# A change to a kernel

A Trainium2 kernel in raw Bass. Each change is traced through the code before it is run; then its result is given, and at the end why.

## The inputs

From the reference program:

~~~python
D_MODEL = 1024
BATCH = 1
SEQ = 256
DEPTH = 2
MEM_LEN = 256
MIX_WIDTH = D_MODEL
HG_WIDTH = MIX_WIDTH // 2
HG_HEADS = 4
HG_DK = HG_WIDTH // HG_HEADS
HG_DV = HG_WIDTH // HG_HEADS
HG_CHUNK = 64
ATT_WIDTH = MIX_WIDTH - HG_WIDTH
ATT_HEADS = 8
ATT_DH = ATT_WIDTH // ATT_HEADS
DILATED_PATTERNS = ((128, 1), (512, 4), (2048, 16))
ROPE_THETA = 10000.0
X_HEADS = 4
X_DH = D_MODEL // X_HEADS
N_GROUPS = 4
EXPERTS_PER_GROUP = 4
N_EXPERTS = N_GROUPS * EXPERTS_PER_GROUP
TOP_K_IN_GROUP = 2
EXPERT_FF = 512
NORM_EPS = 1e-6
IN_PROJ_WIDTH = 4 * HG_WIDTH + 3 * ATT_WIDTH
IN_SPLITS = (HG_WIDTH, 2 * HG_WIDTH, 3 * HG_WIDTH, 4 * HG_WIDTH,
             4 * HG_WIDTH + ATT_WIDTH, 4 * HG_WIDTH + 2 * ATT_WIDTH)
kernel_name = 'hybrid_hgrn2_dilated_attn_hmoe'
F32 = jnp.float32
_drawn_inputs = setup_inputs
def setup_inputs(seed: int = 0) -> dict:
    key = jax.random.key(seed)
    ks = jax.random.split(key, 24)
    def w(k, shape, fan_in):
        return jax.random.normal(k, shape, F32) * (fan_in ** -0.5)
    def gain(k, shape):
        return 1.0 + 0.02 * jax.random.normal(k, shape, F32)
    return {
        'x': jax.random.normal(ks[0], (BATCH, SEQ, D_MODEL), F32),
        'mem': jax.random.normal(ks[1], (BATCH, MEM_LEN, D_MODEL), F32),
        'positions': (jnp.arange(SEQ, dtype=jnp.int32)[None, :]
                      + jax.random.randint(ks[2], (BATCH, 1), 0, 4096, dtype=jnp.int32)),
        'norm_mix': gain(ks[3], (DEPTH, D_MODEL)),
        'w_in': w(ks[4], (DEPTH, D_MODEL, IN_PROJ_WIDTH), D_MODEL),
        'hg_lower_bounds': 1.0 + 0.1 * jax.random.normal(ks[5], (DEPTH, HG_WIDTH), F32),
        'hg_out_norm': gain(ks[6], (DEPTH, HG_WIDTH)),
        'w_out': w(ks[7], (DEPTH, MIX_WIDTH, D_MODEL), MIX_WIDTH),
        'norm_cross': gain(ks[8], (DEPTH, D_MODEL)),
        'norm_mem': gain(ks[9], (DEPTH, D_MODEL)),
        'wq_x': w(ks[10], (DEPTH, D_MODEL, D_MODEL), D_MODEL),
        'wkv_x': w(ks[11], (DEPTH, D_MODEL, 2 * D_MODEL), D_MODEL),
        'wo_x': w(ks[12], (DEPTH, D_MODEL, D_MODEL), D_MODEL),
        'norm_ffn': gain(ks[13], (DEPTH, D_MODEL)),
        'w_router_group': w(ks[14], (DEPTH, D_MODEL, N_GROUPS), D_MODEL),
        'w_router_expert': w(ks[15], (DEPTH, D_MODEL, N_EXPERTS), D_MODEL),
        'w_gate': w(ks[16], (DEPTH, N_EXPERTS, D_MODEL, EXPERT_FF), D_MODEL),
        'w_up': w(ks[17], (DEPTH, N_EXPERTS, D_MODEL, EXPERT_FF), D_MODEL),
        'w_down': w(ks[18], (DEPTH, N_EXPERTS, EXPERT_FF, D_MODEL), EXPERT_FF),
        'norm_final': gain(ks[19], (D_MODEL,)),
    }
def setup_inputs(seed=0):
    import zlib
    import numpy as np
    out = dict(_drawn_inputs(seed))
    spreads = {}
    factors = {'norm_cross': 4.041, 'norm_mem': 3.051, 'norm_final': 2.844}
    for name, (base, spread) in spreads.items():
        noise = np.random.default_rng([zlib.crc32(name.encode()), seed]).standard_normal(out[name].shape)
        drawn = base * np.exp(spread * noise) if base else spread * noise
        out[name] = __import__('jax').numpy.asarray(drawn.astype(out[name].dtype))
    for name, factor in factors.items():
        out[name] = (out[name] * factor).astype(out[name].dtype)
    return out
~~~

## The kernel

This version passes the check below. Parts that the changes do not touch are left out, as marked.

~~~python
import math
from contextlib import ExitStack
import numpy as np
import concourse.bass as bass
from concourse import mybir
P = 128
ALU = mybir.AluOpType
ACT = mybir.ActivationFunctionType
F32 = mybir.dt.float32
I32 = mybir.dt.int32
BF16 = mybir.dt.bfloat16
AX = mybir.AxisListType.X
D = 1024
# ... lines 14 to 18 left out
ATT_HEADS = 8
# ... lines 20 to 25 left out
W = 512
NEG = -1.0e30
EPS = 1e-6
ROPE_THETA = 10000.0
SLOTS = 7
# ... lines 31 to 40 stand in the diff
FIRST_SEVENTHS = [("m1", "A"), ("m2", "D")]
BETWEEN = [[("m6", "D"), ("m5", "D")], [("m7", "D"), ("m3", "D")], [("hg0", "D")], [("hg1", "D")],
           [("aq0", "D")], [("aq1", "D")], [("ak0", "D")], [("ak1", "D")]]
def job_list():
    quarters = [(m, c) for m in range(M) for c in range(2)]
    jobs = [(f"t1_{m}{c}", "D") for m, c in quarters]
    jobs += [("h_1", "A"), ("h_5", "A"), ("h_6", "A"), ("h_2", "D"), ("h_3", "D"), ("h_7", "D"), ("h_4", "A")]
    jobs += FIRST_SEVENTHS
    for j, some in enumerate(BETWEEN):
        jobs += some + [(f"lev{j}_{m}", "D") for m in range(M)]
    jobs += [("m4", "D")] + [(f"{name}{m}", "A") for name in ("qT", "kT") for m in range(M)]
    jobs += [("cross", "D")]
    jobs += [(f"hp{m}", "D") for m in range(M)]
    jobs += [(f"s{k}", "D") for k in range(6)] + [(f"t2_{m}", "A") for m in range(M)]
    jobs += [(f"et{k}", "DA"[k % 2]) for k in range(6)]
    jobs += [("ap0", "D"), ("ap1", "A")]
    jobs += [(f"wo{n}{m}", "D") for m in range(M) for n in range(2)]
# ... lines 58 to 66 stand in the diff
NJ = len(JOBS)
EMPTIER = dict(JOBS)
# ... lines 69 to 76 stand in the diff
        begun.add(name)
        bank_of[name], before[name] = free.pop(0)
    for name in NAMES + more:
        for early, at in OPENED_AT.items():
            if at == name:
                begin(early)
        if name in more:
            free.sort(key=lambda bank: bank[0] in FIRST_ROWS)
        if name in ONTO:
            bank_of[name], before[name] = bank_of[ONTO[name]], ONTO[name]
        elif name not in begun:
            begin(name)
        if name not in ONTO.values():
            free.append((bank_of[name], name))
# ... lines 91 to 97 stand in the diff
    for layer in range(DEPTH):
        units = UNITS[KV_UNITS if layer else 0:]
# ... lines 100 to 114 stand in the diff
        had.append((layer, key))
    return places
PLACES = unit_places()
# ... lines 118 to 124 left out
DENSE_JOBS = 20
# ... lines 126 to 129 left out
def put_off(layer, p):
    return p + 1 < PAIRS and (layer + 1 < DEPTH or p < PAIRS // 2)
def in_parts(layer, p):
    return layer + 1 < DEPTH and put_off(layer, p)
def rows_first(layer, p):
    return not put_off(layer, p - 1) if p else layer + 1 < DEPTH
def routed_counts(layer):
# ... lines 137 to 149 left out
class Chain:
    def __init__(self, eng, sem, base=0):
        self.eng, self.sem, self.base, self.n = eng, sem, base, 0
    def link(self, ins):
        self.n += 1
        ins.then_inc(self.sem, 1)
        self.eng.wait_ge(self.sem, self.base + self.n)
def trunk(nc, x_in, mem_in, pos_in, inv_in, gains_in, og_in, w_mix, w_router, w_experts, nf_in, out):
    ctx = ExitStack()
    with ctx:
        def sb(name, shape, dt=F32):
            return ctx.enter_context(nc.sbuf_tensor(name, shape, dt))
        def sem(name):
            return ctx.enter_context(nc.semaphore(name))
        ring = sb("ring", [P, SLOTS, 4096])
# ... lines 165 to 174 left out
        av = late[:, 3 * M * W:].rearrange("p (m n) -> p m n", m=M)
        work = sb("work", [P, 4, HG_HEADS * T])
        S = late[:, 2 * M * W:3 * M * W].rearrange("p (m a t) -> p m a t", m=M, a=HG_HEADS)
        PT = sb("PT", [P, 3, ATT_HEADS, P])
# ... lines 179 to 195 left out
        before = sb("before", [P, P], BF16)
# ... lines 197 to 223 left out
        banks = [ctx.enter_context(nc.psum_tensor(f"bank{i}", [P, W], F32)) for i in range(8)]
        loaded = [[sem(f"loaded{s}_{half}") for half in range(2)] for s in range(SLOTS + 4)]
# ... lines 226 to 242 left out
        empt = {"A": sem("emptied_by_scalar"), "D": sem("emptied_by_vector")}
# ... lines 244 to 247 left out
        f_exp, h_weight_sum = sem("f_exp"), sem("h_weight_sum")
# ... lines 249 to 254 stand in the diff
        rot_done = sem("rot_done")
# ... lines 256 to 296 left out
        def bank(name):
            return banks[BANK[name]]
        def wait_job(eng, L, name):
            eng.wait_ge(job_done, L * NJ + NAMES.index(name) + 1)
        def wait_emptied(eng, L, name):
            who = EMPTIER[name]
            eng.wait_ge(empt[who], L * EMPTIED[who] + NTH[name])
        def slot_view(slot):
            if slot < SLOTS:
                return ring[:, slot, :]
            return {LATE: late[:, :], KEYS: keys[:, :, :, :].rearrange("p a c t -> p (a c t)"), WORK: E, SPARE: both[:, :]}[slot]
        def unit(name, L=0):
            return slot_view(PLACES[L, name][0]).rearrange("p (c n) -> p c n", c=C)
        def wait_loaded(eng, L, key, half):
            slot, nth, _ = PLACES[L, key]
            eng.wait_ge(loaded[slot][half], 16 * nth)
        def wait_free(eng, L, key, half=1):
            slot, _, had = PLACES[L, key]
            if had is None or slot >= SLOTS and had[0] != L:
                if slot >= SLOTS:
                    wait_job(eng, L, {LATE: "ap1", KEYS: "sx11", WORK: "pt11", SPARE: "px3"}[slot])
                return
            l, old = had
            if isinstance(old, tuple):
                first = (3 * PAIRS + 1) * l + 1
                eng.wait_ge(slots_read, first + (0 if half == 0 and old in ((0, 0), (0, 1)) else 3 * old[0] + old[1] // 2 + 1))
            elif old in UNITS[:KV_UNITS]:
                eng.wait_ge(kv_done, 2 * UNITS.index(old) + 2)
            else:
                wait_job(eng, l, LAST_USE[old])
        def later(view, j):
            h = 1 << (j - 1)
            return view.rearrange("p (b u i) -> p b u i", u=2, i=h)[:, :, 1, :]
        def shares_to(k):
# ... lines 331 to 337 left out
        for j in range(1, 7):
            tots.append(TOT[:, :, off:off + (T >> j)])
            off += T >> j
        def token_sums(i):
            return xs[:, :, :].rearrange("p m (i c t) -> p (m i) c t", c=4, t=P)[:, i, :, :]
        def rows_block(m, k):
            return hT[:, 4 * k:4 * k + 4, m * P:(m + 1) * P]
        def weight_block(L, name, k):
            return unit(name, L)[:, 4 * k:4 * k + 4, :]
        def q_block(L, m, n):
            return QxT[:, 4 * n:4 * n + 4, m * P:(m + 1) * P]
        def q_found(name):
            return bank(name)[:, :].rearrange("p (n t) -> p n t", t=P)
# ... lines 351 to 402 left out
        def either_way(eng, L, routed, dense, routed_first=None, routed_last=None, dense_first=None, dense_last=None):
            eng.wait_ge(flag_done, L + 1)
# ... lines 405 to 421 left out
        def _(sp):
            for m in range(M):
                sp.dma_start(E[:, m * D:(m + 1) * D], mem_in[m * P:(m + 1) * P, :]).then_inc(mem_loaded[m], 16)
            def load_half(slot, src, half):
                n = C * W // 2
                sp.dma_start(slot_view(slot)[:, half * n:(half + 1) * n], src[:, half * n:(half + 1) * n]).then_inc(loaded[slot][half], 16)
# ... lines 428 to 430 left out
            for L in range(DEPTH):
                for u, name in enumerate(UNITS):
# ... lines 433 to 437 left out
                    slot = PLACES[L, name][0]
# ... lines 439 to 441 left out
                for i, key in enumerate(EXPERT_UNITS):
                    slot, _, had = PLACES[L, key]
                    if had == (L, (0, 0)):
                        for half in range(2):
                            for two in EXPERT_UNITS[i:i + 2]:
                                wait_free(sp, L, two, half)
# ... lines 448 to 450 left out
                    elif last(L) and key[0] >= PAIRS // 2:
                        if key[1] % 2:
                            continue
                        two = EXPERT_UNITS[i:i + 2]
# ... lines 455 to 471 left out
        def _(pe):
            def wait_unit(L, name):
                for half in range(2):
                    wait_loaded(pe, L, name, half)
# ... lines 476 to 527 left out
            def layers_from(L, sums_read=None):
                if L == 0:
                    for j in range(7):
                        if j == 4:
                            pe.wait_ge(mem_kept, 4)
                        kv_job(j, banks[j], unit(UNITS[j // 2]), hT, parts=lambda half: wait_loaded(pe, L, UNITS[j // 2], half))
# ... lines 534 to 551 left out
                def h_seventh(name):
                    rows_at, sums_at, weights, weights_at = {
# ... lines 554 to 557 left out
                    if name in ("h_1", "h_2"):
                        wait_loaded(pe, L, "hq", int(name[2]) - 1)
# ... lines 560 to 564 left out
                    if sums_at:
                        pe.wait_ge(token_sum, 4 * L + sums_at)
                    if weights_at:
                        pe.wait_ge(h_weight_sum, 4 * L + weights_at)
# ... lines 569 to 579 left out
                def seventh(name):
                    rows_at, sums_at, weights, weights_at = {
# ... lines 582 to 587 left out
                    if name == "m3":
                        wait_unit(L, "av")
                    if sums_at:
                        pe.wait_ge(token_sum, 4 * L + sums_at)
                    if weights_at:
                        pe.wait_ge(weight_sum, 7 * L + weights_at)
# ... lines 594 to 599 left out
                for j, some in enumerate(BETWEEN):
# ... lines 601 to 605 left out
                    if j == 0:
                        pe.wait_ge(f_done, 2 * L + 2)
                        wait_emptied(pe, L, "h_4")
# ... lines 609 to 670 left out
                def shares_T(k):
# ... lines 672 to 674 left out
                    else:
                        jb, h0 = k % 2, 4 * (k // 4)
# ... lines 677 to 714 left out
                for g in range(2):
                    wait_emptied(pe, L, f"et{4 * g}")
                    wait_emptied(pe, L, f"et{(3, 5)[g]}")
                    if g == 0:
                        wait_emptied(pe, L, "et2")
# ... lines 720 to 728 left out
                def q_seventh(name):
                    rows_at, sums_at, weights, weights_at = {
# ... lines 731 to 734 left out
                    if name in ("q_1", "q_2"):
                        wait_loaded(pe, L, "q1", int(name[2]) - 1)
                        wait_emptied(pe, L, f"t3_0{int(name[2]) - 1}")
                    if sums_at:
                        pe.wait_ge(q_token_sum, 4 * L + sums_at)
                    if weights_at:
                        pe.wait_ge(q_weight_sum, 4 * L + weights_at)
# ... lines 742 to 754 left out
                def memory_scores(g, m, ready):
                    wait_emptied(pe, L, ready)
# ... lines 757 to 763 left out
                def memory_weights(g):
                    pe.wait_ge(px_scaled, 4 * L + 2 * g + 2)
                    for jb in range(2):
                        transposes(L, f"pt{g}{jb}", [Px[:, m, 2 * g + i, jb * P:(jb + 1) * P] for i in range(2) for m in range(M)])
                def memory_values(g):
                    wait_emptied(pe, L, f"pt{g}1")
                    for h in (2 * g, 2 * g + 1):
                        b = open_bank(L, f"px{h}")
                        for half in range(2):
                            n = h * T + half * P
                            for jb in range(2):
                                last = nc.tensor.matmul(b[:, half * T:(half + 1) * T], Vx[:, jb, n:n + P],
                                                        PTx[:, jb, h, :, :].rearrange("p m t -> p (m t)"), start=(jb == 0), stop=(jb == 1))
                        close(last)
                memory_scores(0, 1, "q_7")
                memory_scores(0, 0, "q_3")
                q_seventh("q_4")
                memory_scores(1, 0, "q_2")
                memory_weights(0)
                memory_scores(1, 1, "q_4")
# ... lines 784 to 811 stand in the diff
                    if m == 0:
                        pe.wait_ge(router_loaded, 16 * (L + 1))
                    b = open_bank(L, f"rt{m}")
                    for c in range(C):
                        if c % 4 == 0:
                            wait_emptied(pe, L, f"t5_{m}{c // 4}")
                        for i in range(2):
                            part = slice(HALF * i, HALF * (i + 1))
# ... lines 820 to 839 stand in the diff
                        last = nc.tensor.matmul(b[:, k * P:(k + 1) * P], xs[:, m, (4 * c2 + k) * P:(4 * c2 + k + 1) * P], hot[:, m, :],
                                                start=(m == 0 and k == 0), stop=(m == 1 and k == 3), skip_group_check=True)
                    return last
                def router_kv(i, chunks=range(C)):
                    if L + 1 < DEPTH:
                        name = f"router_kv{i}"
                        if chunks[0] == 0:
                            wait_emptied(pe, L, BANK_BEFORE[name])
                        if i == 0:
# ... lines 849 to 855 stand in the diff
                    if L + 1 == DEPTH:
# ... lines 857 to 872 left out
                def fill(p, s, quarters=range(4)):
                    for q in quarters:
                        if L + 1 == DEPTH and p + 1 == PAIRS and s >= 2:
                            pe.wait_ge(last_loaded[s - 2][q], 16)
                        elif q % 2 == 0:
# ... lines 878 to 926 left out
                def turned(p):
# ... lines 928 to 935 left out
                    for half in range(2):
                        pe.wait_ge(r_act[L], 2 * p + 1 + half)
# ... lines 938 to 1024 left out
        def _(act):
# ... lines 1026 to 1047 left out
            act.wait_ge(trig_arg, 1)
            nc.scalar.activation(cosT[:, :, :], cosT[:, :, :], ACT.Sin)
# ... lines 1050 to 1057 stand in the diff
                unused = hT[:, :, :].rearrange("p c t -> p (c t)") if l + 1 == DEPTH else rot
                for m in range(M):
# ... lines 1060 to 1065 left out
            for L in range(DEPTH):
                act.wait_ge(y_done, 2 * L)
                with nc.allow_non_contiguous_dma(reason="one row to all partitions"):
                    act.dma_start(og[:, :], og_in[L:L + 1, :].rearrange("l n -> (l n)").partition_broadcast(P)).then_inc(og_loaded, 16)
                def empty(name, dst, func=ACT.Copy, scale=1.0, view=None):
                    wait_job(act, L, name)
                    src = bank(name)[:, :] if view is None else view
                    nc.scalar.activation(dst, src, func, scale=scale).then_inc(empt["A"], 1)
                def halves(name):
                    return bank(name)[:, :].rearrange("p (a t) -> p a t", a=2)
                def empty_kv(l, j, b):
                    act.wait_ge(kv_done, 8 * l + j + 1)
                    if j < 4:
                        dst, src = KT[:, 2 * j:2 * j + 2, :], b[:, :].rearrange("p (a t) -> p a t", a=2)
                    else:
                        dst, src = Vx[:, j % 2, ((j - 4) // 2) * W:((j - 4) // 2 + 1) * W], b[:, :]
                    nc.scalar.activation(dst, src, ACT.Copy).then_inc(kv_emptied, 1)
# ... lines 1083 to 1106 left out
                for m in range(M):
                    wait_job(act, L, f"hg{m}")
                    nc.scalar.activation(gg[:, m, :], bank(f"hg{m}")[:, :], ACT.Exp, scale=-1.0).then_inc(gate_exp, 1)
# ... lines 1110 to 1113 left out
                for m in range(M):
                    wait_job(act, L, f"hp{m}")
                    nc.scalar.activation(rot[:, m * W:(m + 1) * W], bank(f"hp{m}")[:, :], ACT.Square).then_inc(hsq_done, 1)
# ... lines 1117 to 1128 left out
                for k in (1, 3, 5):
                    empty(f"et{k}", shares_to(k), view=bank(f"et{k}")[:, :].rearrange("p (h t) -> p h t", t=P))
# ... lines 1131 to 1133 left out
                else:
                    with nc.allow_non_contiguous_dma(reason="one row to all partitions"):
                        act.dma_start(final_gain, nf_in.partition_broadcast(P)).then_inc(nf_loaded, 16)
                squares(6 * L + 2, ("wo10", "wo11"))
                act.wait_ge(hms_done, 2 * L + 2)
                for name, m, n in (("q_1", 0, 1), ("q_6", 0, 0), ("q_5", 1, 0)):
                    empty(name, q_block(L, m, n), view=q_found(name))
                for k, (g, m) in enumerate(SX_ORDER):
                    if k == 2:
                        empty("q_4", q_block(L, 1, 1), view=q_found("q_4"))
                    act.wait_ge(xmax_done, 4 * L + k + 1)
                    for i in range(2):
                        h = 2 * g + i
                        last = nc.scalar.activation(Px[:, m, h, :], bank(f"sx{g}{m}")[:, i * T:(i + 1) * T], ACT.Exp,
                                                    bias=xmx[:, m, h:h + 1], scale=X_DH ** -0.5, accum_out=xden[:, m, h:h + 1])
# ... lines 1149 to 1155 stand in the diff
                                                scale=rstd[:, m:m + 1], accum_out=gsum[:, m:m + 1])
                last.then_inc(lexp_done, 1)
# ... lines 1158 to 1169 left out
                def routed(p):
                    if p == 0:
                        units_read(p, "half")
# ... lines 1173 to 1183 left out
                    for half in range(2):
                        act.wait_ge(r_jobs[L], ROUTED[L][p, f"act{half}"])
                        nc.scalar.activation(ractT_of[L][:, 2 * half:2 * half + 2, :], banks[ACT_BANK[half]][:, 0:2 * P].rearrange("p (c t) -> p c t", c=2),
                                             ACT.Copy).then_inc(r_evac[L], 1)
                    act.wait_ge(r_jobs[L], ROUTED[L][p, "weights"])
                    weights = banks[7][:, 0:M * P].rearrange("p (m t) -> p m t", m=M)
                    if in_parts(L, p):
                        nc.scalar.activation(gatedT, weights, ACT.Copy, accum_out=gate_of_slot).then_inc(r_evac[L], 1)
                    else:
                        nc.scalar.activation(gatedT, weights, ACT.Copy).then_inc(r_evac[L], 1)
# ... lines 1194 to 1232 left out
        def _(pool):
# ... lines 1234 to 1239 left out
            nc.gpsimd.iota(PT[:, 1, 1, :].bitcast(I32), pattern=[[0, P]], base=0, channel_multiplier=1).then_inc(iota_done, 1)
# ... lines 1241 to 1263 left out
            for L in range(DEPTH):
# ... lines 1265 to 1271 left out
                minus = nc.gpsimd.tensor_tensor
                def h_weights(i, dst, one, two):
                    minus(dst, one, two, ALU.subtract).then_inc(h_weight_sum, 1)
# ... lines 1275 to 1277 left out
                for name in ("hf", "hq"):
                    for half in range(2):
                        wait_loaded(pool, L, name, half)
                wait_free(pool, L, H_SUMS)
# ... lines 1282 to 1289 left out
                wait_job(pool, L, "h_1")
# ... lines 1291 to 1296 left out
                for half in range(2):
                    wait_loaded(pool, L, "hi", half)
                    wait_loaded(pool, L, "av", half)
                wait_free(pool, L, SUMS)
# ... lines 1301 to 1313 left out
                for j in range(7):
# ... lines 1315 to 1323 left out
                    if 1 <= j <= 4:
                        wait_job(pool, L, "m1")
                        weight_sums(minus(b11[:, j - 1, :], b21[:, j - 1, :], t2[:, j - 1, :], ALU.subtract))
                for m in range(M):
# ... lines 1328 to 1333 stand in the diff
                with pool.If(fullest <= CAP):
                    pool.wait_ge(rows_zeroed, 16)
# ... lines 1336 to 1345 left out
        def _(dve):
# ... lines 1347 to 1370 left out
            V.tensor_tensor(ex[1], lb[1], mx, ALU.subtract).then_inc(lb_max, 1)
# ... lines 1372 to 1443 left out
            for L in range(DEPTH):
# ... lines 1445 to 1457 left out
                for i, (one, two, op) in enumerate(((rows_block(1, 0), rows_block(1, 1), ALU.add), (token_sums(0), rows_block(0, 0), ALU.subtract),
                                                    (rows_block(0, 0), rows_block(1, 0), ALU.subtract), (rows_block(0, 1), token_sums(1), ALU.subtract))):
                    V.tensor_tensor(token_sums(i), one, two, op).then_inc(token_sum, 1)
                    dve.wait_ge(token_sum, 4 * L + i + 1)
                def add_seventh(name, dst, src, ready):
                    wait_emptied(dve, L, ready)
# ... lines 1464 to 1466 left out
                def h_sum(name, to, m, ready):
                    wait_emptied(dve, L, ready)
# ... lines 1469 to 1593 left out
                for k in (0, 2, 4):
                    wait_job(dve, L, f"et{k}")
                    emptied(V.tensor_copy(shares_to(k), bank(f"et{k}")[:, :].rearrange("p (h t) -> p h t", t=P)))
                wait_job(dve, L, "ap0")
# ... lines 1598 to 1611 stand in the diff
                def p_tokens(i, dst, one, two, op):
                    V.tensor_tensor(dst, one, two, op).then_inc(p_token_sum, 1)
                    dve.wait_ge(p_token_sum, 4 * L + i)
                def add_out(n, m):
                    wait_job(dve, L, f"wo{n}{m}")
                    xv = x[:, m, n * W:(n + 1) * W]
                    emptied(V.tensor_tensor(xv, bank(f"wo{n}{m}")[:, :], xv, ALU.add))
                for name in ("q0", "q1"):
                    for half in range(2):
                        wait_loaded(dve, L, name, half)
                wait_free(dve, L, Q_SUMS)
# ... lines 1623 to 1627 left out
                wait_emptied(dve, L, "wo10")
# ... lines 1629 to 1632 left out
                wait_emptied(dve, L, "wo11")
# ... lines 1634 to 1636 left out
                q_tokens(1, token_sums(0), rows_block(1, 0), rows_block(1, 1), ALU.add)
                q_tokens(2, token_sums(1), token_sums(0), rows_block(0, 0), ALU.subtract)
                q_tokens(3, token_sums(2), rows_block(0, 0), rows_block(1, 0), ALU.subtract)
                q_tokens(4, token_sums(3), rows_block(0, 1), token_sums(1), ALU.subtract)
                def q_sum(name, m, n, ready):
                    wait_emptied(dve, L, ready)
                    wait_job(dve, L, name)
# ... lines 1644 to 1657 stand in the diff
                    mv = xmx[:, m, 2 * g:2 * g + 2]
                    link(V.tensor_reduce(mv, bank(f"sx{g}{m}")[:, :].rearrange("p (h s) -> p h s", s=T), AX, ALU.max, negate=True))
# ... lines 1660 to 1666 left out
                def memory_kept(g):
                    for jb in range(2):
                        wait_job(dve, L, f"pt{g}{jb}")
                        emptied(V.tensor_copy(PTx[:, jb, 2 * g:2 * g + 2, :, :],
                                              bank(f"pt{g}{jb}")[:, :].rearrange("p (h m t) -> p h m t", h=2, t=P)))
                def values_kept(h):
                    wait_job(dve, L, f"px{h}")
                    emptied(V.tensor_copy(hT[:, 2 * h:2 * h + 2, :], bank(f"px{h}")[:, :].rearrange("p (a t) -> p a t", t=T)))
# ... lines 1675 to 1680 left out
                memory_max(1, 1)
                memory_share(1, 0)
# ... lines 1683 to 1710 stand in the diff
                    link(V.tensor_copy(pad8[:, m, 0:N_GROUPS], found[:, 0:N_GROUPS]))
                    link(V.max(top8[:, m, :], pad8[:, m, :]))
# ... lines 1713 to 1721 left out
                    link(V.max_index(idx8[:, m, :].bitcast(mybir.dt.uint32), top8[:, m, :], elog[:, m, :]))
                    link(V.tensor_copy(idxf[:, m, :], idx8[:, m, :].bitcast(mybir.dt.uint32)))
# ... lines 1724 to 1737 stand in the diff
                def first_hot(m, done):
                    link(V.tensor_scalar(hot1[:, m, :], columns[:, :], slotf[:, m, 0:1], None, ALU.is_equal))
# ... lines 1740 to 1746 stand in the diff
                choose(1)
                link(V.tensor_scalar(minus_rstd, rstd, -1.0, None, ALU.mult))
                V.tensor_tensor(ngmx, gmax, minus_rstd, ALU.mult).then_inc(lmax_done, 1)
                V.tensor_tensor(e2.unsqueeze(2), top8[:, :, 1:2], top8[:, :, 0:1], ALU.subtract).then_inc(lmax_done, 1)
                wait_job(dve, L, "rank")
                bk = bank("rank")
                V.tensor_reduce(mostf, bk[:, N_EXPERTS:2 * N_EXPERTS], AX, ALU.max)
                emptied(V.tensor_tensor(rank[:, 1, :], top16, bk[:, 0:N_EXPERTS], ALU.subtract))
# ... lines 1755 to 1782 left out
                def routed(p):
                    inner = Chain(dve, r_chain[L], ROUTED_LINKS * p)
                    if p:
                        dve.wait_ge(r_jobs[L], ROUTED[L][p - 1, "weights"])
# ... lines 1787 to 1806 left out
                    if in_parts(L, p):
# ... lines 1808 to 1810 left out
                        for n in range(2):
                            part = slice(n * W, (n + 1) * W)
                            dve.wait_ge(r_evac[L], EVACUATIONS * p + 4 + n)
                            V.scalar_tensor_tensor(y_rest, banks[5 + n][:, :], gate_of_slot, y_high[:, part], ALU.mult, ALU.subtract).then_inc(r_rest[L], 1)
                            dve.wait_ge(r_mid[L], 2 * p + n + 1)
                            V.tensor_tensor(y_low[:, part], y_rest, y_mid[:, part], ALU.subtract).then_inc(r_rest[L], 1)
# ... lines 1817 to 1827 left out
                def dense(p):
                    inner = Chain(dve, d_chain[L], DENSE_LINKS * p + 2)
                    jobs = DENSE_JOBS * p
                    for b2 in range(2):
                        for m in range(M):
# ... lines 1833 to 1837 left out
                            dve.wait_ge(d_jobs[L], jobs + 10 * b2 + 2 + m + 1)
# ... lines 1839 to 1842 left out
                        for m in range(M):
                            for n in range(2):
                                dve.wait_ge(d_jobs[L], jobs + 10 * b2 + 4 + 3 * m + 1 + n + 1)
# ... lines 1846 to 1895 left out
~~~

## The check

Each version is built for the chip and then run in the instruction-level simulator with its race detector on. The run must end, and the outputs must be finite and agree with the reference within bounds. A version can fail by a data race, a semaphore race, a deadlock, NaN or inf, wrong values, a read of memory that it has not written, or a refusal by the build. The simulator fills memory that was never written with NaN and refuses most reads of bytes that still belong to an earlier tile.

## Change 1, to the kernel above

~~~diff
--- before.py
+++ after.py
@@ -31,10 +31,9 @@
 LATE, KEYS, WORK, SPARE = SLOTS, SLOTS + 1, SLOTS + 2, SLOTS + 3
 MORE_SLOTS = [{4: WORK}, {0: LATE, 5: KEYS, 6: WORK, 7: SPARE}]
 UNITS = ["k0", "k1", "v0", "v1", "hf", "hq", "hi", "av", "hg", "aq", "ak", "o0", "o1", "q0", "q1", "p0", "p1"]
-H_SUMS, SUMS, Q_SUMS, P_SUMS = "hsums", "sums", "qsums", "psums"
-ALL_SUMS = (H_SUMS, SUMS, Q_SUMS, P_SUMS)
-SAME_SLOT = {P_SUMS: Q_SUMS}
-SUMS_AFTER = {"hq": H_SUMS, "av": SUMS, "q1": Q_SUMS, "p1": P_SUMS}
+H_SUMS, SUMS, Q_SUMS = "hsums", "sums", "qsums"
+ALL_SUMS = (H_SUMS, SUMS, Q_SUMS)
+SUMS_AFTER = {"hq": H_SUMS, "av": SUMS, "q1": Q_SUMS}
 KV_UNITS = 4
 TOP, HALF, QUARTER = 7, P // 2, P // 4
 PAIRS = N_EXPERTS // 2
@@ -58,9 +57,9 @@
     jobs += [("t3_00", "D"), ("t3_01", "D"), ("q_1", "A"), ("t3_10", "D"), ("t3_11", "D"), ("q_2", "D"), ("q_6", "A"), ("q_5", "A"), ("q_7", "D"), ("q_3", "D"), ("sx01", "A"), ("sx00", "A"),
              ("q_4", "A"), ("sx10", "A")]
     jobs += [(f"pt0{jb}", "D") for jb in range(2)] + [("sx11", "A"), ("px0", "D"), ("px1", "A")]
-    jobs += [(f"pt1{jb}", "D") for jb in range(2)] + [("p_1", "D"), ("px2", "D"), ("px3", "A")]
-    jobs += [(f"p_{i}", "D") for i in (7, 6, 5, 4)]
-    jobs += [("t5_00", "D"), ("t5_01", "D"), ("p_2", "D"), ("rt0", "D"), ("rank0", "D"), ("p_3", "D"), ("t5_10", "D"), ("t5_11", "D"), ("rt1", "D")]
+    jobs += [(f"pt1{jb}", "D") for jb in range(2)] + [("px2", "D"), ("px3", "A")]
+    jobs += [(f"p_{i}", "D") for i in (1, 5, 2, 3, 6)]
+    jobs += [("t5_00", "D"), ("t5_01", "D"), ("p_7", "D"), ("rt0", "D"), ("rank0", "D"), ("p_4", "D"), ("t5_10", "D"), ("t5_11", "D"), ("rt1", "D")]
     return jobs + [("rank", "D")]
 JOBS = job_list()
 NAMES = [n for n, _ in JOBS]
@@ -69,8 +68,8 @@
 NTH = {n: sum(w == EMPTIER[n] for _, w in JOBS[:i + 1]) for i, (n, _) in enumerate(JOBS)}
 EMPTIED = {w: sum(x == w for _, x in JOBS) for w in "AD"}
 FIRST_ROWS = (0, 1)
-OPENED_AT = {"wo00": "et0", "wo10": "et0", "wo01": "et2", "wo11": "et2", "p_2": "t5_00"}
-ONTO = {"h_6": "h_1", "h_7": "h_6", "h_4": "h_7", "h_3": "h_5", "q_6": "q_1", "q_7": "q_6", "q_4": "q_7", "q_3": "q_5", "p_6": "p_1", "p_4": "p_7", "p_3": "p_5"}
+OPENED_AT = {"wo00": "et0", "wo10": "et0", "wo01": "et2", "wo11": "et2", "p_1": "px2", "p_7": "t5_00"}
+ONTO = {"h_6": "h_1", "h_7": "h_6", "h_4": "h_7", "h_3": "h_5", "q_6": "q_1", "q_7": "q_6", "q_4": "q_7", "q_3": "q_5", "p_6": "p_1", "p_3": "p_5"}
 def bank_plan(more):
     bank_of, before, free, begun = {}, {}, [(i % 8, None) for i in range(1, 9)], set()
     def begin(name):
@@ -91,7 +90,7 @@
     return bank_of, before
 BANK, BANK_BEFORE = bank_plan(["router_kv0", "router_kv1"])
 LAST_USE = {"hf": "h_7", "hq": "h_4", H_SUMS: "h_4", "hi": "m4", "av": "m3", SUMS: "m5", "aq": "aq1", "ak": "ak1", "hg": "hg1",
-            "o0": "wo01", "o1": "wo11", "q0": "q_3", "q1": "q_4", Q_SUMS: "q_5", "p0": "p_2", "p1": "p_3", P_SUMS: "p_4"}
+            "o0": "wo01", "o1": "wo11", "q0": "q_3", "q1": "q_4", Q_SUMS: "q_4", "p0": "p_7", "p1": "p_4"}
 EXPERT_UNITS = [(p, s) for p in range(PAIRS) for s in range(6)]
 def unit_places():
     order = []
@@ -100,15 +99,13 @@
         for name in units:
             order.append((layer, name, None))
             if name in SUMS_AFTER:
-                order.append((layer, SUMS_AFTER[name], SAME_SLOT.get(SUMS_AFTER[name])))
+                order.append((layer, SUMS_AFTER[name], None))
         more = MORE_SLOTS[layer]
         n = SLOTS + len(more)
         order += [(layer, key, more.get(j % n)) for j, key in enumerate(EXPERT_UNITS)]
     places, at, tenants = {}, 0, {}
     for layer, key, slot in order:
-        if slot in ALL_SUMS:
-            slot = places[layer, slot][0]
-        elif slot is None:
+        if slot is None:
             slot, at = at % SLOTS, at + 1
         had = tenants.setdefault(slot, [])
         places[layer, key] = slot, sum(k not in ALL_SUMS for _, k in had) + 1, had[-1] if had else None
@@ -249,6 +246,7 @@
         token_sum, weight_sum = sem("token_sum"), sem("weight_sum")
         q_token_sum, q_weight_sum = sem("q_token_sum"), sem("q_weight_sum")
         p_token_sum, p_weight_sum = sem("p_token_sum"), sem("p_weight_sum")
+        p_chunk, half_done = sem("p_chunk"), sem("half_done")
         q_done = sem("q_done")
         k_done = sem("k_done")
         tot_done = sem("tot_done")
@@ -784,28 +782,37 @@
                 memory_values(0)
                 memory_weights(1)
                 def p_seventh(name, chunks=range(4)):
-                    rows_at, sums_at, weights, weights_at = {
-                        "p_1": (rows_block(1, 0), 0, weight_block(L, "p0", 0), 0), "p_2": (rows_block(1, 1), 0, weight_block(L, "p0", 1), 0),
-                        "p_5": (token_sums(0), 2, weight_block(L, P_SUMS, 0), 1), "p_6": (token_sums(1), 3, weight_block(L, P_SUMS, 1), 2),
-                        "p_7": (token_sums(2), 1, weight_block(L, "p1", 0), 3), "p_3": (token_sums(3), 4, weight_block(L, "p1", 1), 0),
-                        "p_4": (rows_block(0, 1), 0, weight_block(L, "p0", 0), 4)}[name]
-                    if name == "p_1":
-                        wait_loaded(pe, L, "p0", 0)
+                    rows_at, sums_at, weights, summed = {
+                        "p_1": (rows_block(0, 0), 0, weight_block(L, "p1", 0), None), "p_2": (rows_block(0, 1), 0, weight_block(L, "p1", 1), None),
+                        "p_5": (token_sums(0), 1, weight_block(L, "p1", 0), 0), "p_6": (token_sums(1), 2, weight_block(L, "p0", 1), 2),
+                        "p_7": (token_sums(2), 4, weight_block(L, "p0", 0), 1), "p_3": (token_sums(3), 3, weight_block(L, "p0", 1), None),
+                        "p_4": (rows_block(1, 1), 0, weight_block(L, "p1", 1), 3)}[name]
+                    if name == "p_1" and chunks[0] == 0:
+                        wait_loaded(pe, L, "p1", 0)
                         wait_emptied(pe, L, "px0")
                         wait_emptied(pe, L, "px1")
+                    if name == "p_2":
+                        wait_loaded(pe, L, "p1", 1)
+                    if name == "p_3":
+                        wait_loaded(pe, L, "p0", 1)
                     if sums_at:
                         pe.wait_ge(p_token_sum, 4 * L + sums_at)
-                    if weights_at:
-                        pe.wait_ge(p_weight_sum, 4 * L + weights_at)
                     b = open_bank(L, name) if chunks[0] == 0 else bank(name)
                     for c in chunks:
+                        if summed is not None:
+                            pe.wait_ge(p_weight_sum, 16 * L + 4 * summed + c + 1)
                         last = nc.tensor.matmul(b[:, :], rows_at[:, c, :], weights[:, c, :], start=(name not in ONTO and c == 0),
                                                 stop=(c == 3), skip_group_check=(name in ONTO))
+                        if summed is None and c < 3:
+                            last.then_inc(p_chunk, 1)
                     if chunks[-1] == 3:
                         close(last)
                 NR = N_GROUPS + N_EXPERTS
-                def rows_turned(m, ready):
-                    wait_emptied(pe, L, ready)
+                def rows_turned(m):
+                    if m:
+                        wait_emptied(pe, L, "p_4")
+                    else:
+                        pe.wait_ge(half_done, L + 1)
                     for c2 in range(2):
                         transposes(L, f"t5_{m}{c2}", by_columns(x, m, c2))
                 def logits(m):
@@ -820,20 +827,21 @@
                             last = nc.tensor.matmul(b[part, 0:NR], hT[:, c, m * P + HALF * i:m * P + HALF * (i + 1)], router[:, c, :],
                                                     start=(c == 0), stop=(c == C - 1))
                     close(last)
-                p_seventh("p_1")
+                p_seventh("p_1", range(2))
                 memory_values(1)
-                for i in (7, 6, 5, 4):
+                p_seventh("p_1", range(2, 4))
+                for i in (5, 2, 3, 6):
                     p_seventh(f"p_{i}")
-                p_seventh("p_2", range(2))
-                rows_turned(0, "p_4")
-                p_seventh("p_2", range(2, 4))
+                p_seventh("p_7", range(2))
+                rows_turned(0)
+                p_seventh("p_7", range(2, 4))
                 logits(0)
                 NE = N_EXPERTS
-                p_seventh("p_3", range(3))
+                p_seventh("p_4", range(3))
                 pe.wait_ge(chosen_done, 2 * L + 1)
                 b = open_bank(L, "rank0")
                 close(nc.tensor.matmul(b[:, 0:NE], before[:, :], chosen[:, 0, :], start=True, stop=True))
-                p_seventh("p_3", range(3, 4))
+                p_seventh("p_4", range(3, 4))
                 def gather(m, c2):
                     b = banks[FIRST_ROWS[c2]]
                     for k in range(4):
@@ -849,7 +857,7 @@
                             pe.wait_ge(memg_done, 1)
                         next_kv(i, banks[BANK[name]], chunks)
                 router_kv(0, range(1))
-                rows_turned(1, "p_3")
+                rows_turned(1)
                 router_kv(0, range(1, 2))
                 logits(1)
                 def keep_busy():
@@ -1050,8 +1058,10 @@
             nc.scalar.activation(sinT[:, :, :], sinT[:, :, :], ACT.Sin).then_inc(tables_done, 1)
             def squares(count, ready=None, unused=sq):
                 for m in range(M):
-                    if ready:
+                    if ready and ready[m]:
                         wait_emptied(act, L, ready[m])
+                    elif ready:
+                        act.wait_ge(half_done, L + 1)
                     nc.scalar.activation(unused, x[:, m, :], ACT.Square, accum_out=ss[:, m:m + 1]).then_inc(sq_done, 1)
                     act.wait_ge(sq_done, count + m + 1)
             def squares_of_sums(l):
@@ -1149,7 +1159,7 @@
                     last.then_inc(empt["A"], 1)
                 for h in (1, 3):
                     empty(f"px{h}", hT[:, 2 * h:2 * h + 2, :], view=halves(f"px{h}"))
-                squares(6 * L + 4, ("p_4", "p_3"), PT[:, 2, :, :].rearrange("p h t -> p (h t)"))
+                squares(6 * L + 4, (None, "p_4"), PT[:, 2, :, :].rearrange("p h t -> p (h t)"))
                 act.wait_ge(lmax_done, 2 * L + 1)
                 for m in range(M):
                     last = nc.scalar.activation(lexp[:, m, :], pad8[:, m, 0:N_GROUPS], ACT.Exp, bias=ngmx[:, m:m + 1],
@@ -1328,6 +1338,24 @@
                     pool.wait_ge(hms_done, 2 * L + m + 1)
                     root(hrs[:, m, :], hss[:, m, :], P, HG_HEADS).then_inc(hrs_done, 1)
                 norm(1)
+                p11, p21, p12, p22 = (weight_block(L, name, k) for name in ("p1", "p0") for k in range(2))
+                for name in ("p0", "p1"):
+                    for half in range(2):
+                        wait_loaded(pool, L, name, half)
+                RAW = ("p_1", "p_2", "p_3")
+                def in_place(i, dst, one, two, reader=None):
+                    if i >= 2:
+                        pool.wait_ge(p_weight_sum, 16 * L + 4 * i)
+                    for c in range(4):
+                        if reader and c < 3:
+                            pool.wait_ge(p_chunk, 9 * L + 3 * RAW.index(reader) + c + 1)
+                        elif reader:
+                            wait_job(pool, L, reader)
+                        minus(dst[:, c, :], one[:, c, :], two[:, c, :], ALU.subtract).then_inc(p_weight_sum, 1)
+                in_place(0, p11, p12, p11, "p_1")
+                in_place(1, p12, p22, p12)
+                in_place(2, p22, p22, p11, "p_3")
+                in_place(3, p21, p21, p22, "p_2")
                 norm(2)
                 pool.wait_ge(flag_done, L + 1)
                 fullest = pool.value_load(most[0:1, 0:1], min_val=0, max_val=T)
@@ -1598,14 +1626,9 @@
                 emptied(V.tensor_copy(hT[:, 4:6, :], bank("ap0")[:, :].rearrange("p (a t) -> p a t", t=T)))
                 q11, q21, q12, q22 = (weight_block(L, name, k) for name in ("q1", "q0") for k in range(2))
                 qt1, qt2 = weight_block(L, Q_SUMS, 0), weight_block(L, Q_SUMS, 1)
-                p11, p21, p12, p22 = (weight_block(L, name, k) for name in ("p0", "p1") for k in range(2))
-                pt1, pt2 = weight_block(L, P_SUMS, 0), weight_block(L, P_SUMS, 1)
                 def q_weights(i, dst, one, two):
                     V.tensor_tensor(dst, one, two, ALU.subtract).then_inc(q_weight_sum, 1)
                     dve.wait_ge(q_weight_sum, 4 * L + i)
-                def p_weights(i, dst, one, two):
-                    V.tensor_tensor(dst, one, two, ALU.subtract).then_inc(p_weight_sum, 1)
-                    dve.wait_ge(p_weight_sum, 4 * L + i)
                 def q_tokens(i, dst, one, two, op):
                     V.tensor_tensor(dst, one, two, op).then_inc(q_token_sum, 1)
                     dve.wait_ge(q_token_sum, 4 * L + i)
@@ -1644,14 +1667,7 @@
                     emptied(V.tensor_tensor(q_block(L, m, n), q_found(name), q_block(L, m, n), ALU.add))
                 q_sum("q_2", 0, 1, "q_1")
                 q_weights(4, q11, q21, qt2)
-                for name in ("p0", "p1"):
-                    for half in range(2):
-                        wait_loaded(dve, L, name, half)
-                wait_free(dve, L, P_SUMS)
-                p_weights(1, pt1, p12, p11)
-                p_weights(2, pt2, p22, pt1)
                 q_sum("q_7", 1, 0, "q_5")
-                p_weights(3, p12, p22, p12)
                 q_sum("q_3", 0, 0, "q_6")
                 def memory_max(g, m):
                     wait_job(dve, L, f"sx{g}{m}")
@@ -1683,28 +1699,28 @@
                 memory_share(1, 1)
                 values_kept(0)
                 memory_kept(1)
-                wait_emptied(dve, L, "px0")
-                wait_emptied(dve, L, "px1")
-                p_tokens(1, token_sums(2), rows_block(1, 0), rows_block(0, 0), ALU.subtract)
                 def p_sum(name, *parts):
                     wait_job(dve, L, name)
                     for m, n in parts:
                         xv = x[:, m, n * W:(n + 1) * W]
                         last = V.tensor_tensor(xv, bank(name)[:, :], xv, ALU.add)
                     emptied(last)
-                p_sum("p_1", (1, 0))
                 values_kept(2)
                 wait_emptied(dve, L, "px2")
                 wait_emptied(dve, L, "px3")
-                p_tokens(2, token_sums(0), rows_block(0, 0), rows_block(0, 1), ALU.add)
-                p_tokens(3, token_sums(1), token_sums(0), rows_block(1, 0), ALU.subtract)
-                p_tokens(4, token_sums(3), rows_block(1, 1), token_sums(1), ALU.subtract)
-                p_sum("p_7", (0, 1))
-                p_weights(4, p11, p21, pt2)
-                wait_emptied(dve, L, "p_7")
-                p_sum("p_6", (0, 1), (0, 0), (1, 1))
-                wait_emptied(dve, L, "p_6")
-                p_sum("p_5", (0, 1))
+                p_tokens(1, token_sums(0), rows_block(1, 0), rows_block(1, 1), ALU.add)
+                p_tokens(2, token_sums(1), token_sums(0), rows_block(0, 0), ALU.subtract)
+                p_tokens(3, token_sums(3), rows_block(0, 1), token_sums(1), ALU.subtract)
+                p_tokens(4, token_sums(2), rows_block(0, 0), rows_block(1, 0), ALU.subtract)
+                p_sum("p_1", (0, 0))
+                p_sum("p_5", (1, 1))
+                wait_emptied(dve, L, "p_1")
+                p_sum("p_2", (0, 0))
+                p_sum("p_3", (0, 1))
+                wait_emptied(dve, L, "p_3")
+                wait_job(dve, L, "p_6")
+                V.tensor_tensor(x[:, 0, W:D], bank("p_6")[:, :], x[:, 0, W:D], ALU.add).then_inc(half_done, 1)
+                p_sum("p_6", (1, 0), (1, 1))
                 def choose(m):
                     wait_job(dve, L, f"rt{m}")
                     found = bank(f"rt{m}")[:, 0:N_GROUPS + N_EXPERTS]
@@ -1724,14 +1740,15 @@
                     link(V.tensor_tensor(one2[:, m, :, :], io16.unsqueeze(1).to_broadcast([P, 2, N_EXPERTS]),
                                          idxf[:, m, 0:2].unsqueeze(2).to_broadcast([P, 2, N_EXPERTS]), ALU.is_equal))
                     V.tensor_tensor(chosen[:, m, :], one2[:, m, 0, :], one2[:, m, 1, :], ALU.add).then_inc(chosen_done, 1)
-                p_sum("p_4", (0, 0))
                 rows_T("t5", 0, 24)
-                p_sum("p_2", (1, 0))
+                wait_emptied(dve, L, "p_6")
+                p_sum("p_7", (1, 1), (1, 0))
                 choose(0)
                 scale_tile(L, 2, 0)
                 wait_job(dve, L, "rank0")
                 emptied(V.tensor_tensor(rank[:, 0, :], base16, bank("rank0")[:, 0:N_EXPERTS], ALU.add))
-                p_sum("p_3", (1, 1))
+                wait_emptied(dve, L, "p_7")
+                p_sum("p_4", (1, 0))
                 def slots(m):
                     link(V.tensor_tensor(pick[:, m, :, :], one2[:, m, :, :], rank[:, m, :].unsqueeze(1).to_broadcast([P, 2, N_EXPERTS]), ALU.mult))
                     link(V.tensor_reduce(slotf[:, m, :], pick[:, m, :, :], AX, ALU.add))
@@ -1740,7 +1757,7 @@
                     V.scalar_tensor_tensor(hot[:, m, :], columns[:, :], slotf[:, m, 1:2], hot1[:, m, :], ALU.is_equal, ALU.add).then_inc(done, 1)
                 wait_emptied(dve, L, "rank0")
                 slots(0)
-                wait_emptied(dve, L, "p_3")
+                wait_emptied(dve, L, "p_4")
                 rows_T("t5", 1, 24)
                 scale_tile(L, 2, 1)
                 first_hot(0, r_first[L])
~~~

### Trace

**Step 1. Hunks in order.**
- Constants: `P_SUMS` and `SAME_SLOT` go.
- Jobs: the `p_*` order becomes 1, 5, 2, 3, 6, 7, 4. `OPENED_AT` opens `p_1` at `px2` and `p_7` at `t5_00`. `ONTO` loses `p_4`.
- `LAST_USE`: `Q_SUMS` becomes `q_4`, `p0` becomes `p_7`, `p1` becomes `p_4`.
- `unit_places`: no slot sharing.
- New semaphores `p_chunk` and `half_done`.
- PE: `p_seventh` has new operands, per-chunk waits and `p_chunk` increments; `rows_turned` has new waits.
- ScalarE: `squares` can wait on `half_done`.
- Pool: `in_place` rewrites the `p0` and `p1` units in SBUF.
- DVE: the `p_weights` block goes; token sums and `p_sum` targets are reordered.

**Step 2. Slots.** Layer 0 fills seven slots in turn: k0 0, k1 1, v0 2, v1 3, hf 4, hq 5, hsums 6, hi 0, av 1, sums 2, hg 3, aq 4, ak 5, o0 6, o1 0, q0 1, q1 2, qsums 3, p0 4, p1 5. Experts follow: j0 to 6, j1 to 0, j2 to 1, j3 to 2, j4 to WORK, j5 to 3, j6 to 4, j7 to 5. `P_SUMS` never advanced `at`, so slots do not move. Slot 3 passes from qsums to j5.

Is `q_4` late enough for qsums? DVE reads it in `q_weights(4, q11, q21, qt2)`. By the printed job list, `q_4` comes after `q_1`, `q_2`, `q_6`, `q_5`, `q_7` and `q_3`, so it is the last q job. Nothing reads qsums for p any more. The lines naming q's weight waits are left out.

**Step 3. Banks.** `p_1` takes its bank just before `px2`, and PE issues `p_seventh("p_1", range(2))` before `memory_values(1)`. `p_6` keeps the bank of `p_1` and `p_3` that of `p_5`; each base bank is freed only under the later name. DVE waits for `p_1`, reads the bank, and `p_6` opens it again. `p_7` opens before `t5_00` in both the plan and the issue order. These agree.

**Step 4. `p_chunk` counts.** The raw products are `p_1`, `p_2`, `p_3`, and PE issues them in that order. Each increments at c = 0, 1, 2. In layer 0 `p_1` gives 1..3, `p_2` 4..6, `p_3` 7..9; layer 1 starts at 9. Pool waits for `9 * L + 3 * RAW.index(reader) + c + 1`: 1..3 for `p_1`, 7..9 for `p_3`, 4..6 for `p_2`. For c = 3 it uses the job. The counts match.

**Step 5. `p_weight_sum` and cycles.** Pool posts 16 per layer. `p_5` waits for 1..4, `p_7` for 5..8, `p_6` for 9..12, `p_4` for 13..16. Pool's second pass has no wait, but reads p22 raw and writes p12, which the first pass read. Nothing there reads another pass's result. The third waits for 8, which covers the new p11 that it reads and the second pass's reads of the raw p22 that it overwrites; the fourth waits for 12 because it reads the new p22. Can this deadlock? `p_6` needs the third pass, which needs `p_3`, issued earlier; `p_4` needs the fourth, which needs `p_2`, also earlier. No cycle.

**Step 6. Who still reads `p0` when its slot is given away?** The unpacking `for name in ("p1", "p0") for k in range(2)` makes p11 = p1 half 0, p21 = p1 half 1, p12 = p0 half 0, p22 = p0 half 1. The fourth pass is `in_place(3, p21, p21, p22, "p_2")`, so Pool reads p0 half 1 in four instructions.

The slot of `p0` is freed by `"p0": "p_7"`. `wait_free` for j6, whose `had` is (0, "p0"), does `wait_job(eng, l, LAST_USE[old])`, that is job `p_7`. What has Pool finished by then? PE before that job waits for 12 in `p_6` at c = 3, and for at most 8 in `p_7`. The first PE wait on 13 or more is in `p_4`, issued after `p_7` closes. Between the halves of `p_7` stands `rows_turned(0)`, which waits on `half_done`; that comes from DVE after `p_6`, and no printed DVE line before it waits on Pool's fourth pass.

So nothing printed orders Pool's read of p22 with the load of j6 into slot 4. Half 1 of the load covers chunks 4..7, exactly the chunks Pool reads. Pool's own queue gives SP no order. By the Trainium skill's "DMA: Bandwidth & Descriptors", waiting happens on the issuing sequencer, so `p_7` is the gate SP has. The expert branch of SP for j6 is partly left out; `wait_free` is the printed gate.

**Step 7. Layer 1.** The layer starts at slot 6: hf 6, hq 0, hsums 1, hi 2, av 3, sums 4, hg 5, aq 6, ak 0, o0 1, o1 2, q0 3, q1 4, qsums 5, p0 6, p1 0. With eleven expert places, j9 takes slot 6 after p0. It is (1, 3), outside `key[0] >= PAIRS // 2`, and it meets the same wait on `p_7`. The hole repeats.

**Step 8. `p1`.** Its last PE reader is `p_4`, which waits for all 16 sums, so every Pool access to `p1` is over. That slot is safe.

**Step 9. Algebra.** Token sums are S1 = A21+A22, S2 = S1−A11, S4 = A12−S2, S3 = A11−A21. Pool forms T1, T3, T2 and B21−T2. With `p_6` onto `p_1` and `p_3` onto `p_5`, (0,0) gets P1+P2, (0,1) gets U2+P5+P3, (1,0) gets U2+P7+P4, (1,1) gets U2+P7+P5. Internally this is consistent.

Which columns is B11? The new code uses `p1` for it and adds P1+P2 to x columns 0..511. The former code used `p0` for `p_1` and `p_2` and added both to (1, 0), columns 0..511; its `p1` fed column block 1. No hunk touches the loader or the packing. So `p1` columns now land in the place of `p0` columns, and the two halves of the cross-attention output are exchanged in both layers. The values would be wrong, and that does not depend on timing.

**Step 10. ScalarE and DVE tail.** `half_done` counts one per layer and is posted after the last add to x row tile 0, so `squares` and `rows_turned(0)` see complete rows. Row tile 1 waits for `p_4`, its last add. `p_7` adds to (1,1) and (1,0) after `wait_emptied` on `p_6`. These are ordered.

**Step 11. Forecast.** Two faults remain. The exchanged halves are certain, but show only when the outputs are compared at the end. The missing order between Pool's fourth pass and the load after `p_7` holds on every schedule as far as the printed waits go, and the race detector meets it inside layer 0, before any comparison. Unseen SP lines might add a wait; then wrong values would be the report. The data race is forecast first, wrong values second.

Verdict before the run: it fails with a data race (chance of passing: 3 in 100).

### Result

The version failed with a data race.

~~~text
RaceCondition: Single-core race (core 0)
WRITE(ring) without proper synchronization with prior op READ(ring) which is Pool instruction #77, but this WRITE is only synchronized with Pool instructions through #76. The current op is SDMA packets on HWDGE queue of SP (qSPDynamicHW) engines 0,1,2,3,4,5,6,7,8,9,10,11,12,13,14,15 (#50 on engine 0).
Prior Instruction I-10803 :  PL TensorTensor wait:S[p_chunk]>=4 out=[dt.float32@ring_set+22528:[[28672, 128], [1, 512]]] in=[dt.float32@ring_set+22528:[[28672, 128], [1, 512]], dt.float32@ring_set+18432:[[28672, 128], [1, 512]]] op=AluOpType.subtract  update:S[p_weight_sum]++1
Current Instruction I-120 :  SP DMACopy out=[dt.float32@ring_set+18432:[[28672, 128], [1, 2048]]] in=[dt.float32@in_w_experts_set+1050624:[[4096, 128], [1, 2048]]] queue=qSPDynamicHW mode=Copy oob_is_err=True cce_op=AluOpType.bypass single_packet=False ant_dge_precooked=True  update:S[loaded4_1]+=16
~~~

## Trying a fix

Step 6 found it: Pool #77, at `p_chunk` 4, reads slot 4 at 18432; SP #50 overwrites that half after `p_7`. `p0` must wait for `p_4`, which counts all sixteen sums. Step 9's exchanged columns are mended too, at the `p_sum` targets, so operands and load order stay.

~~~diff
--- before.py
+++ after.py
@@ -91,5 +91,5 @@
 BANK, BANK_BEFORE = bank_plan(["router_kv0", "router_kv1"])
 LAST_USE = {"hf": "h_7", "hq": "h_4", H_SUMS: "h_4", "hi": "m4", "av": "m3", SUMS: "m5", "aq": "aq1", "ak": "ak1", "hg": "hg1",
-            "o0": "wo01", "o1": "wo11", "q0": "q_3", "q1": "q_4", Q_SUMS: "q_4", "p0": "p_7", "p1": "p_4"}
+            "o0": "wo01", "o1": "wo11", "q0": "q_3", "q1": "q_4", Q_SUMS: "q_4", "p0": "p_4", "p1": "p_4"}
 EXPERT_UNITS = [(p, s) for p in range(PAIRS) for s in range(6)]
 def unit_places():
@@ -1713,12 +1713,12 @@
                 p_tokens(3, token_sums(3), rows_block(0, 1), token_sums(1), ALU.subtract)
                 p_tokens(4, token_sums(2), rows_block(0, 0), rows_block(1, 0), ALU.subtract)
-                p_sum("p_1", (0, 0))
-                p_sum("p_5", (1, 1))
+                p_sum("p_1", (0, 1))
+                p_sum("p_5", (1, 0))
                 wait_emptied(dve, L, "p_1")
-                p_sum("p_2", (0, 0))
-                p_sum("p_3", (0, 1))
+                p_sum("p_2", (0, 1))
+                p_sum("p_3", (0, 0))
                 wait_emptied(dve, L, "p_3")
                 wait_job(dve, L, "p_6")
-                V.tensor_tensor(x[:, 0, W:D], bank("p_6")[:, :], x[:, 0, W:D], ALU.add).then_inc(half_done, 1)
+                V.tensor_tensor(x[:, 0, 0:W], bank("p_6")[:, :], x[:, 0, 0:W], ALU.add).then_inc(half_done, 1)
                 p_sum("p_6", (1, 0), (1, 1))
                 def choose(m):
@@ -1749,5 +1749,5 @@
                 emptied(V.tensor_tensor(rank[:, 0, :], base16, bank("rank0")[:, 0:N_EXPERTS], ALU.add))
                 wait_emptied(dve, L, "p_7")
-                p_sum("p_4", (1, 0))
+                p_sum("p_4", (1, 1))
                 def slots(m):
                     link(V.tensor_tensor(pick[:, m, :, :], one2[:, m, :, :], rank[:, m, :].unsqueeze(1).to_broadcast([P, 2, N_EXPERTS]), ALU.mult))
~~~

`p_4` at c = 3 waits for sum 16L + 16, so its job follows every Pool access to `p0` in both layers. SP then waits for one later job, which needs no expert load. The column exchange keeps each add in its row tile, so `half_done` and the `wait_emptied` lines still order them. The left-out SP lines and the waits before `gather` are the remaining risk, smaller than the two faults closed. Chance of passing: 84 in 100.

The patched version passed the check.

The run confirms that the patched version ends in both layers without a race and with values in bounds; it was not run on a chip. No run tested the slot line or the column lines alone. The patch cures the race but adds more order than needed. The forecast's "one later job" is three places on: `rt0` and `rank0` stand before `p_4`. The load is now ordered after them too, though Pool's read needs only the sum 16L + 16. `wait_free` could keep `p_7` and also wait for that count of `p_weight_sum`.

## Why change 1 failed

The rule comes from the code and the message: a slot is free when every engine is done with it, not PE alone. In the kernel before the change, `p_4` waited for the fourth weight sum and PE issued it before `p_2`, the last use of `p0`. A chip could be harmed: by the Trainium skill's DMA page, waiting happens on the issuing sequencer, so nothing else holds the load back (not run).

The trace in hindsight. Step 6 decided it, and its counts hold. The left-out SP lines doubted in steps 6 and 11 added no wait that covers Pool's read. Step 7's repeat in layer 1 was not reached by the failing run, because the check stopped first.

Step 9's second fault, the exchanged column blocks, was not reached either, so no run showed it alone. The patched version does not have it: `p_sum("p_1", (0, 1))`, `p_sum("p_4", (1, 1))` and the lines around them put the output columns of each weight unit in its column block. Step 2 left q's weight waits open, as those lines are left out.

To carry over. When in-place sums on another engine replace a scratch buffer, check for each unit's slot that the next load into it is ordered after the last access by that engine as well as by PE, through the job it waits for or through another semaphore. Check too that the output columns of each weight unit still land in the column block that the unit belongs to.
